# A change to a kernel

A Trainium2 kernel in Tile. Each change is traced through the code before it is run; then its result is given, and at the end why.

## The reference

~~~python
import jax, jax.numpy as jnp
from jax import lax
import numpy as np
D_MODEL = 1024
BATCH = 1
SEQ = 1024
DEPTH = 2
HEAD_DIM = 64
GRID_W = 64
D_FOURIER = D_MODEL // 4
D_LRU = 3 * D_MODEL // 8
D_NA = D_MODEL - D_FOURIER - D_LRU
D_MIX = D_FOURIER + D_LRU + D_NA
N_FOURIER_GROUPS = D_FOURIER // HEAD_DIM
N_LRU_HEADS = D_LRU // HEAD_DIM
N_NA_HEADS = D_NA // HEAD_DIM
D_IN = D_FOURIER + 2 * D_LRU + 3 * D_NA
CONV_W = 4
CONV_PAD_LEFT = 2
CONV_PAD_RIGHT = CONV_W - 1 - CONV_PAD_LEFT
LRU_C = 8.0
NA_KH = 8
NA_KW = 16
D_FF = -(-(8 * D_MODEL) // (3 * 256)) * 256
N_MOD = 6
EPS = 1e-6
kernel_name = "hybrid_fnet_rglru_natten_encoder"
def rms_norm(x, g):
    xf = x.astype(jnp.float32)
    y = xf * lax.rsqrt(jnp.mean(xf * xf, axis=-1, keepdims=True) + EPS)
    return (y * g.astype(jnp.float32)).astype(x.dtype)
def modulate(h, shift, scale):
    return h * (1 + scale[:, None, :]) + shift[:, None, :]
def fourier_mix(u, w_map):
    B, S, _ = u.shape
    ug = u.astype(jnp.float32).reshape(B, S, N_FOURIER_GROUPS, HEAD_DIM)
    f = jnp.real(jnp.fft.fft2(ug, axes=(1, 3), norm="ortho")).astype(u.dtype)
    y = jnp.einsum('bsgd,gde->bsge', f, w_map)
    return y.reshape(B, S, D_FOURIER)
def centred_depthwise_conv(u, w, b):
    S = u.shape[1]
    up = jnp.pad(u, ((0, 0), (CONV_PAD_LEFT, CONV_PAD_RIGHT), (0, 0)))
    y = sum(w[k] * up[:, k:k + S, :] for k in range(CONV_W))
    return y + b
def _linear_recurrence_combine(left, right):
    a_l, b_l = left
    a_r, b_r = right
    return a_l * a_r, a_r * b_l + b_r
def rg_lru_direction(u, w_a, b_a, w_x, b_x, lam, reverse):
    B, S, _ = u.shape
    uh = u.reshape(B, S, N_LRU_HEADS, HEAD_DIM)
    ra = jnp.einsum('bshd,hde->bshe', uh, w_a).reshape(B, S, D_LRU) + b_a
    rx = jnp.einsum('bshd,hde->bshe', uh, w_x).reshape(B, S, D_LRU) + b_x
    r = jax.nn.sigmoid(ra.astype(jnp.float32))
    i = jax.nn.sigmoid(rx.astype(jnp.float32))
    log_a = -LRU_C * r * jax.nn.softplus(-lam.astype(jnp.float32))
    a = jnp.exp(log_a)
    bterm = jnp.sqrt(-jnp.expm1(2.0 * log_a)) * (i * u.astype(jnp.float32))
    _, h = lax.associative_scan(_linear_recurrence_combine, (a, bterm), axis=1, reverse=reverse)
    return h
def neighbourhood_attention(q, k, v, rpb):
    B, S, H, dh = q.shape
    rows = S // GRID_W
    kh = min(NA_KH, rows)
    kw = NA_KW
    qg = q.reshape(B, rows, GRID_W, H, dh) * (HEAD_DIM ** -0.5)
    kg = k.reshape(B, rows, GRID_W, H, dh)
    vg = v.reshape(B, rows, GRID_W, H, dh)
    row_start = jnp.clip(jnp.arange(rows) - kh // 2, 0, rows - kh)
    cols = jnp.arange(GRID_W)
    col_start = jnp.clip(cols - kw // 2, 0, GRID_W - kw)
    col_idx = col_start[:, None] + jnp.arange(kw)[None, :]
    dc = col_idx - cols[:, None] + (NA_KW - 1)
    bias_c = rpb[:, :, dc]
    def one_row(r):
        rs = row_start[r]
        k_band = lax.dynamic_slice_in_dim(kg, rs, kh, axis=1)
        v_band = lax.dynamic_slice_in_dim(vg, rs, kh, axis=1)
        k_win = k_band[:, :, col_idx]
        v_win = v_band[:, :, col_idx]
        q_row = lax.dynamic_index_in_dim(qg, r, axis=1, keepdims=False)
        s = jnp.einsum('bqhd,brqkhd->bhqrk', q_row, k_win)
        dr = rs + jnp.arange(kh) - r + (NA_KH - 1)
        bias = jnp.transpose(bias_c[:, dr], (0, 2, 1, 3))
        s = s.astype(jnp.float32) + bias.astype(jnp.float32)
        p = jax.nn.softmax(s.reshape(B, H, GRID_W, kh * kw), axis=-1)
        p = p.reshape(B, H, GRID_W, kh, kw).astype(v.dtype)
        return jnp.einsum('bhqrk,brqkhd->bqhd', p, v_win)
    out = lax.map(one_row, jnp.arange(rows, dtype=jnp.int32))
    return jnp.transpose(out, (1, 0, 2, 3, 4)).reshape(B, S, H * dh)
def setup_inputs(seed: int = 0) -> dict:
    key = jax.random.key(seed)
    ks = jax.random.split(key, 24)
    f32 = jnp.float32
    def nrm(k, shape, scale):
        return jax.random.normal(k, shape, f32) * scale
    u = jax.random.uniform(ks[12], (DEPTH, 2, D_LRU), f32, minval=0.9, maxval=0.999)
    s = u ** (1.0 / LRU_C)
    lam = jnp.log(s) - jnp.log1p(-s)
    return {
        "x": nrm(ks[0], (BATCH, SEQ, D_MODEL), 1.0),
        "c": nrm(ks[1], (BATCH, D_MODEL), 1.0),
        "w_ada": nrm(ks[2], (DEPTH, D_MODEL, N_MOD * D_MODEL), 0.5 * D_MODEL ** -0.5),
        "b_ada": nrm(ks[3], (DEPTH, N_MOD * D_MODEL), 0.02),
        "g_mix": 1.0 + nrm(ks[4], (DEPTH, D_MODEL), 0.02),
        "g_ffn": 1.0 + nrm(ks[5], (DEPTH, D_MODEL), 0.02),
        "w_in": nrm(ks[6], (DEPTH, D_MODEL, D_IN), D_MODEL ** -0.5),
        "w_fourier": nrm(ks[7], (DEPTH, N_FOURIER_GROUPS, HEAD_DIM, HEAD_DIM), HEAD_DIM ** -0.5),
        "conv_w": nrm(ks[8], (DEPTH, CONV_W, D_LRU), 0.5),
        "conv_b": nrm(ks[9], (DEPTH, D_LRU), 0.02),
        "lru_w_a": nrm(ks[10], (DEPTH, 2, N_LRU_HEADS, HEAD_DIM, HEAD_DIM), HEAD_DIM ** -0.5),
        "lru_b_a": nrm(ks[11], (DEPTH, 2, D_LRU), 0.02),
        "lru_w_x": nrm(ks[13], (DEPTH, 2, N_LRU_HEADS, HEAD_DIM, HEAD_DIM), HEAD_DIM ** -0.5),
        "lru_b_x": nrm(ks[14], (DEPTH, 2, D_LRU), 0.02),
        "lru_lambda": lam,
        "na_rpb": nrm(ks[15], (DEPTH, N_NA_HEADS, 2 * NA_KH - 1, 2 * NA_KW - 1), 0.1),
        "w_out": nrm(ks[16], (DEPTH, D_MIX, D_MODEL), D_MIX ** -0.5),
        "w_ffn_gate": nrm(ks[17], (DEPTH, D_MODEL, D_FF), D_MODEL ** -0.5),
        "w_ffn_up": nrm(ks[18], (DEPTH, D_MODEL, D_FF), D_MODEL ** -0.5),
        "w_ffn_down": nrm(ks[19], (DEPTH, D_FF, D_MODEL), D_FF ** -0.5),
        "g_final": 1.0 + nrm(ks[20], (D_MODEL,), 0.02),
    }
def reference(x, c, w_ada, b_ada, g_mix, g_ffn, w_in, w_fourier, conv_w, conv_b,
              lru_w_a, lru_b_a, lru_w_x, lru_b_x, lru_lambda, na_rpb, w_out,
              w_ffn_gate, w_ffn_up, w_ffn_down, g_final):
    B, S, _ = x.shape
    c_act = jax.nn.silu(c)
    o1 = D_FOURIER
    o2 = o1 + D_LRU
    o3 = o2 + D_LRU
    o4 = o3 + D_NA
    o5 = o4 + D_NA
    for l in range(DEPTH):
        mod = c_act @ w_ada[l] + b_ada[l]
        sh1, sc1, gt1, sh2, sc2, gt2 = jnp.split(mod, N_MOD, axis=-1)
        h = modulate(rms_norm(x, g_mix[l]), sh1, sc1)
        p = h @ w_in[l]
        p_f, p_x, p_g = p[..., :o1], p[..., o1:o2], p[..., o2:o3]
        q = p[..., o3:o4].reshape(B, S, N_NA_HEADS, HEAD_DIM)
        k = p[..., o4:o5].reshape(B, S, N_NA_HEADS, HEAD_DIM)
        v = p[..., o5:].reshape(B, S, N_NA_HEADS, HEAD_DIM)
        y_f = fourier_mix(p_f, w_fourier[l])
        u = centred_depthwise_conv(p_x, conv_w[l], conv_b[l])
        h_fwd = rg_lru_direction(u, lru_w_a[l, 0], lru_b_a[l, 0], lru_w_x[l, 0],
                                 lru_b_x[l, 0], lru_lambda[l, 0], reverse=False)
        h_bwd = rg_lru_direction(u, lru_w_a[l, 1], lru_b_a[l, 1], lru_w_x[l, 1],
                                 lru_b_x[l, 1], lru_lambda[l, 1], reverse=True)
        y_l = jax.nn.gelu(p_g) * (h_fwd + h_bwd).astype(p_g.dtype)
        y_n = neighbourhood_attention(q, k, v, na_rpb[l])
        y = jnp.concatenate([y_f, y_l, y_n], axis=-1) @ w_out[l]
        x = x + gt1[:, None, :] * y
        h = modulate(rms_norm(x, g_ffn[l]), sh2, sc2)
        f = (jax.nn.silu(h @ w_ffn_gate[l]) * (h @ w_ffn_up[l])) @ w_ffn_down[l]
        x = x + gt2[:, None, :] * f
    return rms_norm(x, g_final)
_drawn_inputs = setup_inputs
def setup_inputs(seed=0):
    import zlib
    import numpy as np
    out = dict(_drawn_inputs(seed))
    spreads = {}
    factors = {'g_mix': 4.521,
     'g_ffn': 7.461,
     'lru_b_a': 8.0,
     'lru_b_x': 8.0,
     'na_rpb': 8.0,
     'g_final': 2.909}
    for name, (base, spread) in spreads.items():
        noise = np.random.default_rng([zlib.crc32(name.encode()), seed]).standard_normal(out[name].shape)
        drawn = base * np.exp(spread * noise) if base else spread * noise
        out[name] = __import__('jax').numpy.asarray(drawn.astype(out[name].dtype))
    for name, factor in factors.items():
        out[name] = (out[name] * factor).astype(out[name].dtype)
    return out
~~~

## The kernel

This version passes the check below. Parts that the changes do not touch are left out, as marked.

~~~python
import numpy as np
import concourse.bass as bass
import concourse.tile as tile
from concourse import mybir
F32 = mybir.dt.float32
F32R = mybir.dt.float32r
AF = mybir.ActivationFunctionType
ALU = mybir.AluOpType
P = 128
S = 1024
D = 1024
HALF = 512
DEPTH = 2
GW = 64
ROWS = 16
NFF = 22
FF_GROUPS = [(0, 8), (8, 15), (15, 22)]
NEG = -1.0e30
EPS = 1e-6
U = 1024
CONST = 900
T_F, T_X, T_G, T_Q, T_K = 0, 2, 5, 8, 11
V_GMIX, V_GFFN, V_CW, V_CB, V_BA, V_BX, V_LAM, V_ADA, V_N = 0, 8, 16, 28, 31, 37, 43, 49, 97
NS = ((0, 512), (512, 512))
FILL = (0, 1, 0, 1, 1, 1, 1)
TAIL = ((0, 512), (512, 256), (768, 256))
class Ring:
    def __init__(self, items):
        self.items = list(items)
        self.i = 0
    def __call__(self):
        r = self.items[self.i % len(self.items)]
        self.i += 1
        return r
def key_pairs(rp):
    if rp < 2:
        return 0, 4
    if rp > 5:
        return 4, 4
    return rp - 2, 5
class Trunk:
    def __init__(self, tc, sb, ps, dr, I, out):
        self.tc, self.nc, self.I, self.out = tc, tc.nc, I, out
        self.FA = sb.tile([P, 15 * U + CONST], F32, name="plain")
        self.RA = sb.tile([P, 20 * U], F32R, name="rounded")
        self.PS = ps.tile([P, 8, 512], F32, name="psum")
        self.xs = dr.tile([8, P, S], F32, name="xspill")
        self.X0 = 0
        self.WR = Ring((8 + i) * U for i in range(3))
        self.T0 = 11 * U
        self.M0 = 13 * U
        self.cptr = 15 * U
        self.WH = Ring((16 + 2 * i) * U for i in range(2))
        self.TR = Ring(self.T0 + i * HALF for i in range(4))
        self.ps_all = Ring(range(8))
        self.ps_mm = Ring([0, 1])
        self.steps = None
        self.bgn = 0
    def f(self, off, n, p0=0, p1=P):
        return self.FA[p0:p1, off:off + n]
    def const(self, n):
        o = self.cptr
        self.cptr += n
        assert self.cptr <= 15 * U + CONST
        return o
    def bank(self, b, n=512, p0=0, p1=P):
        return self.PS[p0:p1, b, :n]
    def x(self, k, n):
        c0, w = n
        return self.f(self.X0 + k * U + c0, w)
    def y(self, j, c0=0, n=S, p0=0, p1=P):
        return self.f(self.X0 + j * U + c0, n, p0, p1)
    def h(self, k, n, lo):
        o = (8 * lo + k) * U + n[0]
        return self.RA[:, o:o + n[1]]
    def mm(self, out, lhsT, rhs, start, stop):
        self.nc.tensor.matmul(out=out, lhsT=lhsT, rhs=rhs, start=start, stop=stop)
    def mm3(self, out, lh, ll, rh, rl, start, stop):
        self.mm(out, lh, rh, start, False)
        self.mm(out, lh, rl, False, False)
        self.mm(out, ll, rh, False, stop)
    def act(self, out, in_, func, **kw):
        self.nc.scalar.activation(out=out, in_=in_, func=func, **kw)
    def tt(self, out, a, b, op):
        self.nc.vector.tensor_tensor(out=out, in0=a, in1=b, op=op)
    def stt(self, out, a, s, b, op0, op1):
        self.nc.vector.scalar_tensor_tensor(out=out, in0=a, scalar=s, in1=b, op0=op0, op1=op1)
    def ts(self, out, a, s1, op0, s2=None, op1=None):
        kw = {} if op1 is None else dict(op1=op1)
        self.nc.vector.tensor_scalar(out=out, in0=a, scalar1=s1, scalar2=s2, op0=op0, **kw)
    def split(self, src, hi, lo):
        self.act(hi, src, AF.Copy)
        self.tt(lo, src, hi.bitcast(F32), ALU.subtract)
    def w_load(self, src, n):
        def go():
            raw, o = self.f(self.WR(), n), self.WH()
            hi, lo = self.RA[:, o:o + n], self.RA[:, o + U:o + U + n]
            self.nc.sync.dma_start(out=raw, in_=src)
            self.split(raw, hi, lo)
            return hi, lo
        return go
    def fetch(self):
        self.nxt = next(self.stream, None)
        if self.nxt is not None:
            self.nxtw = self.nxt[0]()
    def pull(self):
        fn, w = self.nxt[1], self.nxtw
        self.fetch()
        self.bg(self.bgn)
        yield from fn(w)
    def run(self, njobs):
        for _ in range(njobs):
            for _ in self.pull():
                pass
    def run_with(self, njobs, side, every):
        i = 0
        for _ in range(njobs):
            for _ in self.pull():
                i += 1
                if i % every == 0:
                    next(side, None)
    def pieces(self, njobs):
        for _ in range(njobs):
            yield from self.pull()
    def setup(self):
        nc = self.nc
        self.vec = self.const(2 * V_N + 8)
        self.ident = self.const(P)
        self.ones = self.const(P)
        self.mod = [self.const(48) for _ in range(DEPTH)]
        self.coef = [self.const(16) for _ in range(DEPTH)]
        self.lam8 = [self.const(12) for _ in range(DEPTH)]
        self.tiny = self.const(36)
        self.st = Ring(self.const(4) for _ in range(12))
        nc.scalar.dma_start(out=self.f(self.T0 + 3 * U, U, 0, 1), in_=self.I["c"])
        nc.scalar.dma_start(out=self.f(self.vec, 2 * V_N + 8), in_=self.I["vecs"])
        nc.scalar.dma_start(out=self.f(self.ident, P), in_=self.I["ident"])
        nc.vector.memset(self.f(self.ones, P), 1.0)
        self.epsc = self.const(1)
        self.dg3 = self.const(P)
        nc.vector.memset(self.f(self.epsc, 1), EPS)
        for i in range(2):
            self.mm(self.bank(i), self.f(self.ones, P, 0, 1), self.f(self.T0 + 3 * U + i * HALF, HALF, 0, 1), True, True)
    def silu_c(self):
        self.act(self.f(self.M0, U).rearrange("p (a b) -> p a b", a=2), self.PS[:, 0:2, :], AF.Silu)
    def v(self, l, j, n=1):
        return self.f(self.vec + l * V_N + j, n)
    def softplus(self, l):
        lam = self.v(l, V_LAM, 6)
        t = [self.f(self.tiny + 6 * i, 6) for i in range(6)]
        o = self.lam8[l]
        self.ts(t[0], lam, -1.0, ALU.mult)
        self.tt(t[1], lam, t[0], ALU.max)
        self.act(t[2], t[1], AF.Exp, scale=-1.0)
        self.ts(t[3], t[2], 2.0, ALU.add)
        self.nc.vector.reciprocal(out=t[3], in_=t[3])
        self.tt(t[2], t[2], t[3], ALU.mult)
        self.tt(t[3], t[2], t[2], ALU.mult)
        self.ts(t[4], t[3], 1.0 / 19, ALU.mult, 1.0 / 17, ALU.add)
        for q in (15, 13, 11, 9, 7, 5, 3, 1):
            self.tt(t[4], t[4], t[3], ALU.mult)
            self.ts(t[4], t[4], 1.0 / q, ALU.add)
        self.tt(t[4], t[4], t[2], ALU.mult)
        self.ts(t[0], t[0], 0.0, ALU.max)
        self.stt(t[4], t[4], 2.0, t[0], ALU.mult, ALU.add)
        self.ts(self.f(o, 6), t[4], 8.0, ALU.mult)
        self.ts(self.f(o + 6, 6), t[4], -8.0, ALU.mult)
    def mod_coef(self, l, which):
        sc = self.f(self.mod[l] + (8 if which == 0 else 32), 8)
        g = self.v(l, V_GMIX if which == 0 else V_GFFN, 8)
        self.stt(self.f(self.coef[l] + 8 * which, 8), sc, 1.0, g, ALU.add, ALU.mult)
    def matvec(self, raw, l, col):
        self.nc.vector.tensor_tensor_reduce(out=raw, in0=raw, in1=self.f(self.M0, U), op0=ALU.mult, op1=ALU.add,
                                            scale=1.0, scalar=0.0, accum_out=self.f(self.mod[l] + col, 1))
    def mod_steps(self, seq):
        raw = self.f(self.M0 + U, U)
        todo = [(l, c, j) for l, c in seq for j in range(8 * c, 8 * c + 8)]
        for i, (l, c, j) in enumerate(todo):
            self.nc.sync.dma_start(out=raw, in_=self.I["ada"][l, j])
            yield
            self.matvec(raw, l, j)
            if j % 8 == 7:
                m = self.f(self.mod[l] + 8 * c, 8)
                self.tt(m, m, self.v(l, V_ADA + 8 * c, 8), ALU.add)
    def bg(self, n):
        for _ in range(n):
            if self.steps is not None and next(self.steps, 0) == 0:
                self.steps = None
    def bg_all(self):
        while self.steps is not None:
            self.bg(1)
    def sumsq(self, n, k, acc, s, eng):
        if k == 0:
            self.act(acc, self.x(k, n), AF.Square)
        else:
            self.act(s, self.x(k, n), AF.Square)
            eng.tensor_tensor(out=acc, in0=acc, in1=s, op=ALU.add)
    def rstd(self, n, acc, ss, bank, eng=None):
        for k in range(8):
            self.sumsq(n, k, acc, ss[k % 2], eng or self.nc.vector)
        yield
        self.rstd_end(n, acc, bank)
    def rstd_end(self, n, acc, bank):
        b = self.bank(bank, n[1])
        self.mm(b, self.f(self.ones, P), acc, True, True)
        self.act(acc, b, AF.Sqrt, scale=1.0 / D, bias=self.f(self.epsc, 1))
        self.nc.vector.reciprocal(out=acc, in_=acc)
    def h_tile(self, l, which, n, k, t, rs, eng=None):
        (eng or self.nc.vector).tensor_tensor(out=t, in0=self.x(k, n), in1=rs, op=ALU.mult)
        self.h_mod(l, which, n, k, t)
    def h_mod(self, l, which, n, k, t):
        hi, lo = self.h(k, n, 0), self.h(k, n, 1)
        kw = dict(scale=self.f(self.coef[l] + 8 * which + k, 1), bias=self.f(self.mod[l] + 24 * which + k, 1))
        self.act(hi, t, AF.Identity, **kw)
        self.act(t, t, AF.Identity, **kw)
        self.tt(lo, t, hi.bitcast(F32), ALU.subtract)
    def norm(self, l, which, n, bank, eng=None):
        acc = self.f(self.T0 + n[0], HALF)
        ts = [self.f(self.T0 + HALF * i, HALF) for i in (2, 3)]
        yield from self.rstd(n, acc, ts, bank, eng)
        for k in range(8):
            self.h_tile(l, which, n, k, ts[k % 2], acc, eng)
        yield
    def proj(self, w, n, bank, evac):
        b = self.bank(bank)
        for k in range(8):
            c = slice(k * P, k * P + P)
            self.mm3(b, w[0][:, c], w[1][:, c], self.h(k, n, 0), self.h(k, n, 1), k == 0, k == 7)
            if k == 7:
                evac(b)
            yield
    def jobs(self):
        for l in range(DEPTH):
            yield from self.mix_jobs(l)
            yield from self.ffn_jobs(l)
    def w_in_job(self, l, t, ns, banks, evac):
        def fn(w):
            for n in ns:
                yield from self.proj(w, n, banks(), lambda b, n=n: evac(t, n, b))
        return self.w_load(self.I["w_in"][l, t], U), fn
    def mix_jobs(self, l):
        job = lambda t, ns: self.w_in_job(l, t, ns, self.ps_mm, self.evac_tile)
        if l:
            for n in NS:
                for t in (T_X, T_X + 1, T_X + 2, T_G):
                    yield job(t, (n,))
            for t in (T_G + 1, T_G + 2):
                yield job(t, NS)
        for t in (T_F, T_F + 1)[l == 0:]:
            yield job(t, NS)
        yield from self.v_jobs(l)
        qk = lambda t, s, bk: self.w_in_job(l, t, NS, bk, self.qk_evac(s))
        yield qk(T_Q, 0.125, self.ps_mm)
        yield from self.dft_jobs(l)
        yield qk(T_K, 1.0, self.ps_mm)
        for pr in (1, 2):
            yield qk(T_Q + pr, 0.125, Ring([0]))
            yield qk(T_K + pr, 1.0, Ring([0]))
        yield from self.w_out_jobs(l)
    def evac_tile(self, t, n, b):
        j = t if t < T_X else (t + 3 if t < T_G else t - 3)
        self.act(self.y(j, *n), b, AF.Copy)
    def start(self):
        nc, l = self.nc, 0
        A, B = NS
        xq = iter([(n, k) for n in NS for k in range(8)])
        def load_x(cnt):
            for _ in range(cnt):
                n, k = next(xq)
                nc.sync.dma_start(out=self.x(k, n), in_=self.I["xT"][k, :, n[0]:n[0] + n[1]])
        tiles = (T_X, T_X + 1, T_X + 2, T_G, T_G + 1, T_G + 2, T_F)
        NT = len(tiles)
        NW = NT * P
        with self.tc.tile_pool(name="start", bufs=1) as pool:
            WT = pool.tile([P, 12 * NW], F32R, name="startw")
            AT = pool.tile([P, 5 * U], F32, name="starta")
            raws = Ring([AT[:, i * U:(i + 1) * U] for i in range(5)] + [self.f(self.M0 + U, U)])
            wts = []
            acc, accb = [self.f(self.T0 + HALF * i, HALF) for i in range(2)]
            ts = [self.f(self.T0 + HALF * i, HALF) for i in (2, 3)]
            tb = [AT[:, i * HALF:(i + 1) * HALF] for i in range(4)]
            b1 = self.f(self.tiny, 8)
            def fetch(k):
                rs = [raws() for _ in range(2)]
                for i in range(2):
                    nc.sync.dma_start(out=rs[i], in_=self.I["ada"][0, 8 * (1 - i) + k])
                raw = self.f(self.WR(), NW)
                nc.sync.dma_start(out=raw, in_=self.I["w_in0"][k])
                return rs, raw
            def prep(k, rs, raw):
                if k < 2:
                    o = self.WH.items[k]
                    hi, lo = self.RA[:, o:o + NW], self.RA[:, o + NW:o + 2 * NW]
                else:
                    o = (k - 2) * 2 * NW
                    hi, lo = WT[:, o:o + NW], WT[:, o + NW:o + 2 * NW]
                wts.append((hi, lo))
                self.matvec(rs[0], 0, 8 + k)
                self.matvec(rs[1], 0, k)
                self.stt(self.f(self.coef[0] + k, 1), self.f(self.mod[0] + 8 + k, 1), b1[:, k:k + 1],
                         self.v(0, V_GMIX + k, 1), ALU.add, ALU.mult)
                m = self.f(self.mod[0] + k, 1)
                self.tt(m, m, self.v(0, V_ADA + k, 1), ALU.add)
                if k == 0:
                    self.rstd_end(A, acc, 7)
                self.split(raw, hi, lo)
            def prods(n, k, i, b):
                hi, lo = wts[k]
                c = slice(i * P, i * P + P)
                self.mm3(self.bank(b), hi[:, c], lo[:, c], self.h(k, n, 0), self.h(k, n, 1), k == 0, k == 7)
                if k == 7:
                    self.evac_tile(tiles[i], n, self.bank(b))
            with self.tc.manual_schedule(engines={mybir.EngineType.DVE, mybir.EngineType.Activation,
                                                  mybir.EngineType.Pool}):
                load_x(8)
                for q in range(8):
                    self.sumsq(A, q, acc, ts[q % 2], nc.vector)
                    if q == 3:
                        self.silu_c()
                self.ts(b1, self.v(0, V_ADA + 8, 8), 1.0, ALU.add)
                got = [fetch(0), fetch(1), fetch(2)]
                load_x(4)
                for k in range(10):
                    if k < 8:
                        prep(k, *got[k])
                        if k < 5:
                            got.append(fetch(k + 3))
                        if k == 0:
                            load_x(4)
                        self.h_tile(0, 0, A, k, ts[k % 2], acc, nc.gpsimd if k else nc.vector)
                    if 3 <= k < 7:
                        for q in (2 * k - 6, 2 * k - 5):
                            self.sumsq(B, q, accb, ts[q % 2], nc.gpsimd)
                    if k >= 2:
                        if k == 9:
                            for q in range(3):
                                self.h_tile(0, 0, B, q, tb[q % 4], accb, nc.gpsimd)
                        for i in range(NT):
                            prods(A, k - 2, i, i)
                        if k == 7:
                            self.rstd_end(B, accb, 7)
                for q in range(3, 8):
                    self.h_tile(0, 0, B, q, tb[q % 4], accb, nc.gpsimd)
            self.steps = self.mod_steps([(0, 2), (0, 4), (0, 3)])
            for k in range(8):
                for i in range(2):
                    prods(B, k, i, (7, 0)[i])
            self.softplus(0)
            self.softplus(1)
            for i in range(2, NT - 2):
                for k in range(8):
                    prods(B, k, i, i - 1)
            for k in range(8):
                if k == 2:
                    self.fetch()
                for i in range(NT - 2, NT):
                    prods(B, k, i, i - 1)
    def lru_conv(self, l, j):
        px = self.y(5 + j)
        u = self.f(self.T0 + (j % 2) * U, S)
        cw = lambda k: self.v(l, V_CW + k * 3 + j, 1)
        self.act(u, px, AF.Identity, scale=cw(2), bias=self.v(l, V_CB + j, 1))
        for k, s in ((0, -2), (1, -1), (3, 1)):
            a, b = max(0, -s), S - max(0, s)
            self.stt(u[:, a:b], px[:, a + s:b + s], cw(k), u[:, a:b], ALU.mult, ALU.add)
        return u
    def lru(self, l, RT, FT):
        nc = self.nc
        R = lambda i, c0, n: RT[:, i * U + c0:i * U + c0 + n]
        F = lambda i: FT[:, i * U:(i + 1) * U]
        banks = Ring([2, 4])
        for j in range(3):
            u = self.lru_conv(l, j)
            raw = self.f(self.WR(), HALF)
            nc.sync.dma_start(out=raw, in_=self.I["lru_w"][l, j])
            self.split(raw, R(2, 0, HALF), R(2, HALF, HALF))
            self.split(u, R(0, 0, S), R(1, 0, S))
            yield
            for d in range(2):
                for q in range(2):
                    b0 = banks()
                    w = (2 * d + q) * P
                    for n in NS:
                        self.mm3(self.bank(b0 + n[0] // HALF), R(2, w, P), R(2, HALF + w, P),
                                 R(0, *n), R(1, *n), True, True)
                    self.act(F(2 * d + q).rearrange("p (a b) -> p a b", a=2), self.PS[:, b0:b0 + 2, :], AF.Sigmoid,
                             bias=self.v(l, (V_BX if q else V_BA) + 3 * d + j, 1))
                    if d == 0 or q == 0:
                        yield
            for d in range(2):
                nc.gpsimd.tensor_tensor(out=F(2 * d + 1), in0=F(2 * d + 1), in1=u, op=ALU.mult)
            for d in range(2):
                self.act(F(4 + d), F(2 * d), AF.Tanh, scale=self.f(self.lam8[l] + 3 * d + j, 1))
            for d in range(2):
                self.act(F(2 * d), F(2 * d), AF.Exp, scale=self.f(self.lam8[l] + 6 + 3 * d + j, 1))
            sq = F(6)
            for d in range(2):
                self.act(sq, F(2 * d), AF.Square)
                self.stt(F(4 + d), sq, 1.0, F(4 + d), ALU.add, ALU.mult)
            for d in range(2):
                self.act(F(4 + d), F(4 + d), AF.Sqrt)
            for d in range(2):
                a, i, t = F(2 * d), F(2 * d + 1), F(4 + d)
                self.tt(i, i, t, ALU.mult)
                if d:
                    a, i, t = a[:, ::-1], i[:, ::-1], t[:, ::-1]
                nc.vector.tensor_tensor_scan(out=t, data0=a, data1=i, initial=0.0, op0=ALU.mult, op1=ALU.add)
            self.tt(self.y(5 + j), F(4), F(5), ALU.add)
    def lru_end(self):
        for j in range(3):
            self.act(self.y(2 + j), self.y(2 + j), AF.Gelu_apprx_tanh)
            self.tt(self.y(2 + j), self.y(2 + j), self.y(5 + j), ALU.mult)
    def v_jobs(self, l):
        banks = [6, 7, 0, 1]
        for n in NS:
            for kp in range(4):
                def fn(w, n=n, kp=kp):
                    for kk in range(2):
                        k = 2 * kp + kk
                        o = slice(kk * 384, kk * 384 + 384)
                        for c in range(4):
                            cc = slice(c * P, c * P + P)
                            self.mm3(self.bank(banks[c], 384), self.h(k, n, 0)[:, cc], self.h(k, n, 1)[:, cc],
                                     w[0][:, o], w[1][:, o], k == 0, k == 7)
                            if k == 7:
                                v0 = (4 * (n[0] // HALF) + c) * 768
                                self.split(self.bank(banks[c], 384), self.V[:, v0:v0 + 384],
                                           self.V[:, v0 + 384:v0 + 768])
                            yield
                yield self.w_load(self.I["wv"][l, kp], 768), fn
    def fourier_z(self, l, ZT, CT, pool):
        nc = self.nc
        self.ZT = ZT
# ... lines 434 to 436 left out
        nc.scalar.dma_start(out=self.f(cs, 2 * P), in_=self.I["chan"])
        nc.gpsimd.dma_start(out=alt, in_=self.I["alt"])
        self.fst = [self.st() for _ in range(2)]
        bds = []
        for t in range(2):
# ... lines 442 to 444 left out
            bd = cs + 256 * (1 + t)
            bds.append(bd)
            nc.vector.memset(self.f(bd, 2 * P), 0.0)
            ue, uo = self.f(self.T0 + t * U, HALF), self.f(self.T0 + t * U + HALF, HALF)
            nc.vector.tensor_copy(out=ue[:, 0:1], in_=u[:, 0:1])
            nc.vector.memset(uo[:, 0:1], 0.0)
            rev = u[:, S - 1:HALF:-1]
            self.tt(ue[:, 1:], u[:, 1:HALF], rev, ALU.add)
            self.tt(uo[:, 1:], u[:, 1:HALF], rev, ALU.subtract)
            st = self.fst[t]
            for i in range(2):
                nc.vector.tensor_reduce(out=self.f(st + i, 1), in_=u[:, i::2], axis=mybir.AxisListType.X,
                                        op=ALU.add)
            self.tt(self.f(st, 1), self.f(st, 1), self.f(st + 1, 1), ALU.subtract)
        yield
        for t in range(2):
            wf, bd = cs + 768 + 64 * t, bds[t]
            for i in range(2):
                self.mm(self.PS[:, 2 + t, i * 64:i * 64 + 64], self.f(cs + i * P, P), self.f(wf, 64), True, True)
            for i in range(2):
                for e in range(2):
                    p0, p1 = 64 * e, 64 * e + 64
                    nc.vector.tensor_copy(out=self.f(bd + i * P + 64 * e, 64, p0, p1),
                                          in_=self.PS[p0:p1, 2 + t, i * 64:i * 64 + 64])
        yield
        for t in range(2):
            u, bd, st = self.y(t), bds[t], self.fst[t]
            for i in range(2):
                w = self.f(self.T0 + t * U + i * HALF, HALF)
                b = 4 + i
                for c in range(4):
                    self.mm(self.PS[:, b, c * P:c * P + P], w[:, c * P:c * P + P],
                            self.f(bd + i * P, P), True, True)
                z = (2 * t + i) * U
                self.split(self.bank(b), ZT[:, z:z + HALF], ZT[:, z + HALF:z + U])
            b = 2 + t
            self.mm(self.PS[0:1, b, 0:P], u[:, HALF:HALF + 1], self.f(bd, P), True, True)
            self.mm(self.PS[:, b, P:P + 1], self.f(bd, P), self.f(st, 1), True, True)
            z5 = HALF + 2 * t * P
            self.split(self.PS[0:1, b, 0:P], CT[0:1, z5:z5 + P], CT[0:1, z5 + P:z5 + 2 * P])
            nc.vector.tensor_copy(out=self.f(st + 1, 1), in_=self.PS[:, b, P:P + 1])
            yield
    def dft_jobs(self, l):
        banks = [[4, 5], [6, 7]]
        for c in range(4):
            def fn(w, c=c):
                for t in range(2):
                    for i in range(2):
                        z, b = (2 * t + i) * U + c * P, self.bank(banks[t][i])
                        o = slice(i * HALF, i * HALF + HALF)
                        self.mm3(b, self.ZT[:, z:z + P], self.ZT[:, z + HALF:z + HALF + P], w[0][:, o], w[1][:, o],
                                 c == 0, c == 3 and i == 1)
                        yield
                    if c == 3:
                        A, B = [self.bank(x) for x in banks[t]]
                        z5, alt = HALF + 2 * t * P, self.CT[0:1, 0:HALF]
                        self.mm(A, self.CT[0:1, z5:z5 + P], alt, False, False)
                        self.mm(A, self.CT[0:1, z5 + P:z5 + 2 * P], alt, False, True)
                        y = self.y(t)
                        tmp = self.f(self.T0 + t * U, HALF)
                        self.act(tmp, B, AF.Copy)
                        self.tt(y[:, :HALF], A, tmp, ALU.subtract)
                        self.tt(y[:, S - 1:HALF:-1], A[:, 1:], tmp[:, 1:], ALU.add)
                        self.nc.vector.tensor_copy(out=y[:, HALF:HALF + 1], in_=self.f(self.fst[t] + 1, 1))
            yield self.w_load(self.I["dft"][c], U), fn
    def qk_evac(self, scale):
        st = {}
        def evac(t, n, b):
            if n[0] == 0:
                self.qk[t] = st[t] = self.QK()
            o = st[t] + n[0]
            hi, lo = self.QT[:, o:o + n[1]], self.QT[:, o + U:o + U + n[1]]
            self.act(hi, b, AF.Copy, scale=scale)
            self.stt(lo, b, scale, hi.bitcast(F32), ALU.mult, ALU.subtract)
        return evac
    def attention_setup(self, RT, FT):
        self.RT = RT
        self.PT = Ring(U * i for i in range(2))
        self.BI = Ring([self.T0, self.T0 + 1536])
        o = self.T0 + 3072
        self.pfree = [(FT[:, i * 640:(i + 1) * 640], self.f(o + 640 + i * P, P)) for i in range(3)]
        self.pfree.append((self.f(o, 640), self.f(self.dg3, P)))
        self.SB = Ring([2, 4])
        self.TB = Ring([6, 7])
        self.bias = {}
    def bias_load(self, l, head):
        if head < 6 and head not in self.bias:
            self.bias[head] = self.BI()
            self.nc.scalar.dma_start(out=self.f(self.bias[head], 1536), in_=self.I["bias"][l, head])
    def scores(self, head, rp):
        pr, hd = head // 2, head % 2
        p0, p1 = 64 * hd, 64 * hd + 64
        r = lambda o, n: self.QT[p0:p1, o:o + n]
        qo, ko = self.qk[T_Q + pr], self.qk[T_K + pr]
        kp0, nk = key_pairs(rp)
        b0 = self.SB()
        nn, w = (1, 512) if nk == 4 else (2, 320)
        q0 = rp * P
        for i in range(nn):
            k0 = kp0 * P + i * w
            self.mm3(self.PS[:, b0 + i, :w], r(qo + q0, P), r(qo + U + q0, P),
                     r(ko + k0, w), r(ko + U + k0, w), True, True)
        return self.PS[:, b0:b0 + nn, :w]
    def softmax(self, head, rp, sps):
        nc = self.nc
        kp0, nk = key_pairs(rp)
        off = 2 * kp0 - 2 * rp
        bo = self.bias[head] + ((off + 6) * GW if nk == 4 else (18 + off) * GW)
        n = nk * P
        slot = self.pfree.pop(0)
        pt, dg = slot[0][:, :n], slot[1]
        st = self.st()
        sc = lambda i: self.f(st + i, 1)
        a = 1 if nk == 4 else 2
        nc.vector.tensor_tensor_reduce(
            out=pt.rearrange("p (a b) -> p a b", a=a), in0=sps,
            in1=self.f(bo, n).rearrange("p (a b) -> p a b", a=a),
# ... lines 562 to 567 left out
    def transposes(self, units, kp):
        tb = self.TB()
        us = [i for i, u in enumerate(units) if u[0] <= kp < u[0] + u[1]]
        a, b = us[0] * P, (us[-1] + 1) * P
        for i in us:
            k0, nk, pt, dg, _ = units[i]
            self.mm(self.PS[:, tb, i * P:i * P + P], pt[:, (kp - k0) * P:(kp - k0 + 1) * P], dg, True, True)
        po = self.PT()
        ph, pl = self.RT[:, po:po + b - a], self.RT[:, po + HALF:po + HALF + b - a]
        self.split(self.PS[:, tb, a:b], ph, pl)
        return a, b, ph, pl
# ... lines 579 to 636 left out
    def mix(self, l, nb):
# ... lines 638 to 640 left out
        with tc.tile_pool(name=f"v{l}", bufs=1) as vp:
            self.V = vp.tile([P, 6 * U], F32R, name=f"v{l}")
            with tc.tile_pool(name=f"lru{l}", bufs=1) as pool:
                RT = pool.tile([P, 3 * U], F32R, name=f"lr{l}")
                FT = pool.tile([P, 7 * U], F32, name=f"lf{l}")
# ... lines 646 to 663 left out
            with tc.tile_pool(name=f"qk{l}", bufs=1) as qp:
                self.QT = qp.tile([P, 6 * U], F32R, name=f"qk{l}")
                self.QK = Ring(2 * U * i for i in range(3))
                self.qk = {}
                with tc.tile_pool(name=f"fo{l}", bufs=1) as pool:
                    fz = self.fourier_z(l, pool.tile([P, 4 * U], F32R, name=f"fz{l}"), self.QT[:, 4 * U:5 * U], pool)
# ... lines 670 to 680 left out
                with tc.tile_pool(name=f"at{l}", bufs=1) as pool:
                    self.attention_setup(pool.tile([P, 2 * U], F32R, name=f"ar{l}"),
                                         pool.tile([P, 2 * U], F32, name=f"af{l}"))
# ... lines 684 to 689 left out
        def take(g, n):
            for _ in range(n):
                if next(g, 0) == 0:
                    pass
        def drain(g):
            for _ in g:
                pass
# ... lines 697 to 720 left out
    def y_split(self, j):
        self.split(self.y(j), self.RA[:, j * U:(j + 1) * U], self.RA[:, (8 + j) * U:(9 + j) * U])
    def x_load(self, l, m):
        src = self.I["xT"] if l == 0 else self.xs
        self.nc.gpsimd.dma_start(out=self.f(self.X0 + m * U, U), in_=src[m])
    def add_x(self, l, m, n, b, mod):
        self.stt(self.x(m, n), b, self.f(self.mod[l] + mod + m, 1), self.x(m, n), ALU.mult, ALU.add)
    def w_out_part(self, l, m, n, k0, k1, banks):
        def fn(w):
            b = self.bank(banks())
            for k in range(k0, k1):
                c = slice((k - k0) * P, (k - k0 + 1) * P)
                self.mm3(b, w[0][:, c], w[1][:, c], self.h(k, n, 0), self.h(k, n, 1), k == k0, k == k1 - 1)
                if k == k1 - 1:
                    self.add_x(l, m, n, b, 16)
                yield
        return self.w_load(self.I["w_out"][l, m, :, k0 * P:k1 * P], (k1 - k0) * P), fn
    def w_out_jobs(self, l):
        A, B = NS
# ... lines 740 to 744 left out
        def fn(w):
            for m, n in [(m, A) for m in range(7)] + [(0, B), (1, B)]:
                b = self.bank(self.ps_all())
                c = slice(m * P, m * P + P)
                self.mm3(b, w[0][:, c], w[1][:, c], self.h(7, n, 0), self.h(7, n, 1), True, True)
                self.add_x(l, m, n, b, 16)
                yield
# ... lines 752 to 754 left out
    def w_out(self, l):
        A, B = NS
# ... lines 757 to 771 left out
        def gate(w):
            for n in ns:
                def ev(b, n=n):
                    gs[n] = b
                yield from self.proj(w, n, self.ps_all(), ev)
        def up(w):
            for n in ns:
                def ev(b, n=n):
                    t = self.f(self.TR(), HALF)
                    self.act(t, gs[n], AF.Silu)
                    self.tt(t, b, t, ALU.mult)
                    o = 2 * i * U + n[0]
                    self.split(t, self.A[:, o:o + HALF], self.A[:, o + U:o + U + HALF])
                yield from self.proj(w, n, self.ps_all(), ev)
# ... lines 786 to 860 left out
    def final(self, n, i):
        w = n[1]
        acc = self.f(self.T0 + n[0], w)
        ss = [self.f(self.T0 + U + (2 * i + j) * 256 if w == 256 else self.T0 + U + j * HALF, w) for j in range(2)]
        yield from self.rstd(n, acc, ss, self.ps_all())
        for k in range(8):
            self.stt(self.x(k, n), self.x(k, n), self.f(self.vec + 2 * V_N + k, 1), acc, ALU.mult, ALU.mult)
            (self.nc.sync if i == len(TAIL) - 1 else self.nc.gpsimd).dma_start(
                out=self.out[k, :, n[0]:n[0] + w], in_=self.x(k, n))
        yield
    def main(self):
        self.setup()
        self.stream = self.jobs()
        nb = None
        for l in range(DEPTH):
            self.mix(l, nb)
            nb = self.w_out(l)
            with self.tc.tile_pool(name=f"ff{l}", bufs=1) as pool:
                self.A = pool.tile([P, 16 * U], F32R, name=f"a{l}")
                nb = self.ffn(l, nb)
def hybrid_trunk_kernel(tc, I, out):
    with tc.tile_pool(name="sb", bufs=1) as sb, \
            tc.tile_pool(name="ps", bufs=1, space=bass.MemoryType.PSUM) as ps, \
            tc.tile_pool(name="dr", bufs=1, space=bass.MemoryType.DRAM) as dr:
        with tc.manual_schedule(engines={mybir.EngineType.PE}):
            Trunk(tc, sb, ps, dr, I, out).main()
def _constants():
    n = np.arange(512)
    ang = 2.0 * np.pi * ((n[:, None] * n[None, :]) % 1024) / 1024.0
    dft = np.concatenate([np.cos(ang), np.sin(ang)], 1).astype(np.float32).reshape(4, 128, 1024)
    d = np.arange(64)
    a6 = 2.0 * np.pi * ((d[:, None] * d[None, :]) % 64) / 64.0
    chan = np.zeros((128, 256), np.float32)
    for i, t in enumerate((np.cos(a6), np.sin(a6))):
        for e in range(2):
            chan[64 * e:64 * e + 64, 128 * i + 64 * e:128 * i + 64 * e + 64] = t / 256.0
    alt = np.where(np.arange(512) % 2 == 0, 1.0, -1.0).astype(np.float32)[None]
    return dict(dft=dft, chan=chan, alt=alt, ident=np.eye(128, dtype=np.float32))
# ... lines 899 to 913 left out
def _tiles(w, nt):
    w = w.reshape(w.shape[0], 8, 128, nt, 128)
    return w.transpose(0, 3, 2, 1, 4).reshape(w.shape[0], nt, 128, 1024)
def _layout(i):
    a = {k: np.asarray(v) for k, v in i.items()}
    L = DEPTH
# ... lines 920 to 942 left out
        w_in0=np.concatenate([w_in[0, :, 256:1024], w_in[0, :, :128]], -1).reshape(8, 128, 896),
# ... lines 944 to 955 left out
def kernel(**inputs):
# ... lines 957 to 959 left out
    arrays, I = {}, {}
    for name, a in _layout(inputs).items():
        a = np.ascontiguousarray(a)
        arrays[f"in_{name}"] = a
        I[name] = nc.dram_tensor(f"in_{name}", a.shape, mybir.dt.from_np(a.dtype), kind="ExternalInput").ap()
    out = nc.dram_tensor("out_0", (8, 128, S), F32, kind="ExternalOutput").ap()
# ... lines 966 to 970 left out
~~~

## The check

Each version is built for the chip and then run in the instruction-level simulator with its race detector on. The run must end, and the outputs must be finite and agree with the reference within bounds. A version can fail by a data race, a semaphore race, a deadlock, NaN or inf, wrong values, a read of memory that it has not written, or a refusal by the build. The simulator fills memory that was never written with NaN and refuses most reads of bytes that still belong to an earlier tile. Tile gives a tile its slot at its first write; tiles of one tag take their slots in the order in which the code first writes them, while other ready work may be reordered; a deadlock over slots is found when the kernel is built.

## Change 1, to the kernel above

~~~diff
--- before.py
+++ after.py
@@ -139,10 +139,12 @@
         self.epsc = self.const(1)
         self.dg3 = self.const(P)
         nc.vector.memset(self.f(self.epsc, 1), EPS)
+        row = self.f(self.T0 + 3 * U, U, 0, 1)
+        self.act(row, row, AF.Silu)
         for i in range(2):
-            self.mm(self.bank(i), self.f(self.ones, P, 0, 1), self.f(self.T0 + 3 * U + i * HALF, HALF, 0, 1), True, True)
-    def silu_c(self):
-        self.act(self.f(self.M0, U).rearrange("p (a b) -> p a b", a=2), self.PS[:, 0:2, :], AF.Silu)
+            self.mm(self.bank(i), self.f(self.ones, P, 0, 1), row[:, i * HALF:(i + 1) * HALF], True, True)
+    def spread_c(self):
+        self.nc.vector.tensor_copy(out=self.f(self.M0, U).rearrange("p (a b) -> p a b", a=2), in_=self.PS[:, 0:2, :])
     def v(self, l, j, n=1):
         return self.f(self.vec + l * V_N + j, n)
     def softplus(self, l):
@@ -195,9 +197,9 @@
         else:
             self.act(s, self.x(k, n), AF.Square)
             eng.tensor_tensor(out=acc, in0=acc, in1=s, op=ALU.add)
-    def rstd(self, n, acc, ss, bank, eng=None):
+    def rstd(self, n, acc, ss, bank):
         for k in range(8):
-            self.sumsq(n, k, acc, ss[k % 2], eng or self.nc.vector)
+            self.sumsq(n, k, acc, ss[k % 2], self.nc.vector)
         yield
         self.rstd_end(n, acc, bank)
     def rstd_end(self, n, acc, bank):
@@ -205,21 +207,21 @@
         self.mm(b, self.f(self.ones, P), acc, True, True)
         self.act(acc, b, AF.Sqrt, scale=1.0 / D, bias=self.f(self.epsc, 1))
         self.nc.vector.reciprocal(out=acc, in_=acc)
-    def h_tile(self, l, which, n, k, t, rs, eng=None):
-        (eng or self.nc.vector).tensor_tensor(out=t, in0=self.x(k, n), in1=rs, op=ALU.mult)
-        self.h_mod(l, which, n, k, t)
-    def h_mod(self, l, which, n, k, t):
+    def h_tile(self, l, which, n, k, t, rs):
+        self.tt(t, self.x(k, n), rs, ALU.mult)
+        self.h_act(l, which, n, k, t)()
+    def h_act(self, l, which, n, k, t):
         hi, lo = self.h(k, n, 0), self.h(k, n, 1)
         kw = dict(scale=self.f(self.coef[l] + 8 * which + k, 1), bias=self.f(self.mod[l] + 24 * which + k, 1))
         self.act(hi, t, AF.Identity, **kw)
         self.act(t, t, AF.Identity, **kw)
-        self.tt(lo, t, hi.bitcast(F32), ALU.subtract)
-    def norm(self, l, which, n, bank, eng=None):
+        return lambda: self.tt(lo, t, hi.bitcast(F32), ALU.subtract)
+    def norm(self, l, which, n, bank):
         acc = self.f(self.T0 + n[0], HALF)
         ts = [self.f(self.T0 + HALF * i, HALF) for i in (2, 3)]
-        yield from self.rstd(n, acc, ts, bank, eng)
+        yield from self.rstd(n, acc, ts, bank)
         for k in range(8):
-            self.h_tile(l, which, n, k, ts[k % 2], acc, eng)
+            self.h_tile(l, which, n, k, ts[k % 2], acc)
         yield
     def proj(self, w, n, bank, evac):
         b = self.bank(bank)
@@ -274,20 +276,21 @@
         with self.tc.tile_pool(name="start", bufs=1) as pool:
             WT = pool.tile([P, 12 * NW], F32R, name="startw")
             AT = pool.tile([P, 5 * U], F32, name="starta")
-            raws = Ring([AT[:, i * U:(i + 1) * U] for i in range(5)] + [self.f(self.M0 + U, U)])
+            raws = Ring([AT[:, i * U:(i + 1) * U] for i in range(4)] + [self.f(self.M0 + U, U)])
+            sq = [AT[:, 4 * U + i * HALF:4 * U + (i + 1) * HALF] for i in range(2)]
             wts = []
             acc, accb = [self.f(self.T0 + HALF * i, HALF) for i in range(2)]
             ts = [self.f(self.T0 + HALF * i, HALF) for i in (2, 3)]
             tb = [AT[:, i * HALF:(i + 1) * HALF] for i in range(4)]
             b1 = self.f(self.tiny, 8)
             def fetch(k):
+                raw = self.f(self.WR(), NW)
+                nc.sync.dma_start(out=raw, in_=self.I["w_in0"][k])
                 rs = [raws() for _ in range(2)]
                 for i in range(2):
                     nc.sync.dma_start(out=rs[i], in_=self.I["ada"][0, 8 * (1 - i) + k])
-                raw = self.f(self.WR(), NW)
-                nc.sync.dma_start(out=raw, in_=self.I["w_in0"][k])
                 return rs, raw
-            def prep(k, rs, raw):
+            def split_w(k):
                 if k < 2:
                     o = self.WH.items[k]
                     hi, lo = self.RA[:, o:o + NW], self.RA[:, o + NW:o + 2 * NW]
@@ -295,15 +298,17 @@
                     o = (k - 2) * 2 * NW
                     hi, lo = WT[:, o:o + NW], WT[:, o + NW:o + 2 * NW]
                 wts.append((hi, lo))
+                self.split(got[k][1], hi, lo)
+            def coef(k):
+                rs = got[k][0]
                 self.matvec(rs[0], 0, 8 + k)
                 self.matvec(rs[1], 0, k)
                 self.stt(self.f(self.coef[0] + k, 1), self.f(self.mod[0] + 8 + k, 1), b1[:, k:k + 1],
                          self.v(0, V_GMIX + k, 1), ALU.add, ALU.mult)
                 m = self.f(self.mod[0] + k, 1)
                 self.tt(m, m, self.v(0, V_ADA + k, 1), ALU.add)
-                if k == 0:
-                    self.rstd_end(A, acc, 7)
-                self.split(raw, hi, lo)
+            def mult(n, k, t, rs, eng):
+                eng.tensor_tensor(out=t, in0=self.x(k, n), in1=rs, op=ALU.mult)
             def prods(n, k, i, b):
                 hi, lo = wts[k]
                 c = slice(i * P, i * P + P)
@@ -313,34 +318,46 @@
             with self.tc.manual_schedule(engines={mybir.EngineType.DVE, mybir.EngineType.Activation,
                                                   mybir.EngineType.Pool}):
                 load_x(8)
+                got = [fetch(0), fetch(1)]
+                load_x(4)
+                got.append(fetch(2))
+                load_x(4)
                 for q in range(8):
                     self.sumsq(A, q, acc, ts[q % 2], nc.vector)
                     if q == 3:
-                        self.silu_c()
+                        self.spread_c()
                 self.ts(b1, self.v(0, V_ADA + 8, 8), 1.0, ALU.add)
-                got = [fetch(0), fetch(1), fetch(2)]
-                load_x(4)
+                split_w(0)
+                coef(0)
+                self.rstd_end(A, acc, 7)
+                mult(A, 0, ts[0], acc, nc.vector)
                 for k in range(10):
+                    if k < 7:
+                        mult(A, k + 1, ts[(k + 1) % 2], acc, nc.gpsimd)
                     if k < 8:
-                        prep(k, *got[k])
+                        lo = self.h_act(0, 0, A, k, ts[k % 2])
+                        if k < 7:
+                            split_w(k + 1)
+                        lo()
                         if k < 5:
                             got.append(fetch(k + 3))
-                        if k == 0:
-                            load_x(4)
-                        self.h_tile(0, 0, A, k, ts[k % 2], acc, nc.gpsimd if k else nc.vector)
-                    if 3 <= k < 7:
-                        for q in (2 * k - 6, 2 * k - 5):
-                            self.sumsq(B, q, accb, ts[q % 2], nc.gpsimd)
+                        if k < 7:
+                            coef(k + 1)
+                    if 2 <= k < 6:
+                        for q in (2 * k - 4, 2 * k - 3):
+                            self.sumsq(B, q, accb, sq[q % 2], nc.gpsimd)
+                    if k == 9:
+                        for q in range(3):
+                            mult(B, q, tb[q % 4], accb, nc.gpsimd)
+                            self.h_act(0, 0, B, q, tb[q % 4])()
                     if k >= 2:
-                        if k == 9:
-                            for q in range(3):
-                                self.h_tile(0, 0, B, q, tb[q % 4], accb, nc.gpsimd)
                         for i in range(NT):
                             prods(A, k - 2, i, i)
-                        if k == 7:
-                            self.rstd_end(B, accb, 7)
+                    if k == 7:
+                        self.rstd_end(B, accb, 7)
                 for q in range(3, 8):
-                    self.h_tile(0, 0, B, q, tb[q % 4], accb, nc.gpsimd)
+                    mult(B, q, tb[q % 4], accb, nc.gpsimd)
+                    self.h_act(0, 0, B, q, tb[q % 4])()
             self.steps = self.mod_steps([(0, 2), (0, 4), (0, 3)])
             for k in range(8):
                 for i in range(2):
~~~

### Trace

1. The diff, hunk by hunk.
- `setup`: `row` is `FA[0:1, 14U:15U]`. A Silu runs in place on it, then two matmuls spread it into banks 0 and 1. `spread_c` copies those banks to `M0` on VectorE, replacing `silu_c`.
- `rstd`, `h_tile` and `norm` lose `eng`; `h_mod` becomes `h_act`, which returns a deferred subtract.
- `start`: `raws` goes from six items to five (`AT` items 0 to 3, plus `M0 + U`). `sq` takes `AT[:, 4U:5U]` as two halves.
- `fetch`: the weight DMA now comes before the two `ada` DMAs.
- `prep` is divided into `split_w` and `coef`, and `mult` is new.
- Schedule: all three first fetches move ahead of the sums of squares. Multiplies run one step ahead, splits and `coef(k + 1)` move into step k, `sumsq(B)` moves to k = 2..5, and `rstd_end(B)` stays at k = 7.

2. Setup. The scalar queue's DMA fills `f(self.T0 + 3 * U, U, 0, 1)` with `c`, which is the same range as `row`. The Silu reads and writes that one partition. The matmuls take K = 1, M = 128, N = 512 from fp32 operands on partition 0, each filling one bank. Silu before the spread equals spread before Silu, as the ones row only copies. The dependency tracking of Tile orders DMA, activation and matmul.

3. `spread_c` reads `self.PS[:, 0:2, :]` on VectorE, which the Trainium skill's PSUM page allows, and writes fp32 to SBUF at 13U..14U. Its call at q == 3 precedes the first `matvec`, which reads `M0`. Banks 0 and 1 are next written by `prods(A, 0, 0, 0)` and `prods(A, 0, 1, 1)` at k = 2, later in trace order. Closed.

4. Removed `eng` and `h_mod`: does a caller still use them? Printed callers in `start` are rewritten, and `rstd` in `final` passes four arguments. Callers in the left-out lines of `ffn`, `w_out` and `mix` are not visible, so nothing rests on them.

5. New names. `split_w` and `coef` close over `got`, which is assigned before `split_w(0)` runs. `sq`, `mult` and `h_act` are defined before use. `h_act(...)()` completes all three writes.

6. Does the weight ring hold? `WR` has three items, at 8U, 9U and 10U. Fetches 0, 1, 2 take them. `fetch(3)` is traced at k = 0 after `split_w(1)`, and reuses the 8U item, whose reader `split_w(0)` has passed. At k = 4, `fetch(7)` takes the item of fetch 4, read by `split_w(4)` at k = 3. Closed.

7. Does the `ada` ring hold? Each fetch calls `raws()` twice, with five items:
- `fetch(0)`: items 0 and 1, holding `ada[0, 8]` and `ada[0, 0]`.
- `fetch(1)`: items 2 and 3, holding `ada[0, 9]` and `ada[0, 1]`.
- `fetch(2)`: items 4 and 0, holding `ada[0, 10]` and `ada[0, 2]`.
`got.append(fetch(2))` is traced before the sums of squares, and `coef(0)` only after them. So `AT[:, 0:U]` is written with `ada[0, 2]` while `ada[0, 8]` has not been read.

8. Can something let `coef(0)` see the older bytes? `AT` is a single tile, and the ring only gives ranges of it, so no slot wait protects an item. The dependencies follow the traced order: DMA of `ada[0, 8]`, DMA of `ada[0, 2]`, then `self.matvec(rs[0], 0, 8 + k)`. The DMAs are ordered as write after write, and the matvec as read after the last write. The read is therefore well ordered, with no race, and takes the wrong row. `mod[0] + 8` gets the dot product of row 2, for every partition of scale tile 0.

9. Continuing: that `matvec` writes its product in place (`out=raw`), so item 0 now holds `ada[0, 2] * silu(c)`. `coef(2)` later reads item 0 as its `rs[1]` and multiplies by silu(c) a second time, so the shift of tile 2 is wrong too.

10. A middle trip. At k = 0, `fetch(3)` takes items 1 and 2. Item 1 was consumed by `coef(0)`, but item 2 still holds `ada[0, 9]` for `coef(1)`, traced just after the fetch. It becomes `ada[0, 3]`, so the scale of tile 1 is wrong. At k = 1, `fetch(4)` takes items 3 and 4; item 4 is `ada[0, 10]`, due in `coef(2)`, also lost. At k = 4, `fetch(7)` takes items 4 and 0; item 0 holds fetch 5's `ada[0, 13]`, needed by `coef(5)` traced right after. Three fetches stay outstanding, needing six items. The old ring had six items and consumed fetch k before fetch k + 3.

11. Size of the error. `w_ada` entries have scale 0.5 / sqrt(1024), and silu(c) has magnitude of order a half, so a scale entry varies by a few tenths about zero before the added 1. Replacing it by another row's value shifts `coef[0]` by a comparable fraction across tiles, which are then multiplied by `g_mix` near 4.5. All values stay finite: the substituted rows are ordinary weights.

12. Remaining places: `ts`. `mult(A, k + 1)` writes `ts[(k + 1) % 2]`, whose last reader is the subtract `lo()` of step k - 1. `h_act(k)` uses the other half. `sumsq(B)` uses `sq` at `AT[:, 4U:5U]`, no longer in `raws`, and covers q = 0..7 over k = 2..5. Closed.

13. `tb` covers `AT[:, 0:2U]`, items 0 and 1, first written at k = 9. The last reader there is `coef(7)` at k = 6. Closed.

14. PSUM: `rstd_end(A)` and `rstd_end(B)` use bank 7 while `prods(A)` uses banks 0 to 6. The matmuls of A step k - 2 read an `h` completed at step k - 2. In-order engines follow the traced order, with every producer traced before its consumer, so no cycle appears. The new GpSimd operands are all in SBUF.

15. Weighing. The ring overrun of steps 7 to 10 is met on every schedule, since it is fixed in traced order and correctly synchronised. It leaves finite, wrong scale and shift coefficients in layer 0, and these feed the whole first mixing block. The unseen callers of step 4 are only a possible build refusal. The forecast is wrong values.

Verdict before the run: it gives wrong values (chance of passing: 2 in 100).

### Result

The version gave wrong values.

~~~text
output 0 (1, 1024, 1024): relative error 8.678e-01 (under 2e-2 is asked for); farthest at (0, 484, 600): 11.509540557861328 for -11.705972671508789
~~~

## Trying a fix

Steps 7 to 10 found it: five `raws` items cannot hold three outstanding fetches, so wrong `ada` rows enter `coef[0]` and `mod[0]`, giving output 0's relative error 8.678e-01. A repair must consume `coef(k)` before `fetch(k + 2)`; reordering keeps `sq` and takes no further SBUF.

~~~diff
--- before.py
+++ after.py
@@ -321,5 +321,4 @@
                 got = [fetch(0), fetch(1)]
                 load_x(4)
-                got.append(fetch(2))
                 load_x(4)
                 for q in range(8):
@@ -330,4 +329,5 @@
                 split_w(0)
                 coef(0)
+                got.append(fetch(2))
                 self.rstd_end(A, acc, 7)
                 mult(A, 0, ts[0], acc, nc.vector)
@@ -340,8 +340,8 @@
                             split_w(k + 1)
                         lo()
+                        if k < 7:
+                            coef(k + 1)
                         if k < 5:
                             got.append(fetch(k + 3))
-                        if k < 7:
-                            coef(k + 1)
                     if 2 <= k < 6:
                         for q in (2 * k - 4, 2 * k - 3):
~~~

After `coef(k + 1)`, only fetches k + 2 and k + 3 are outstanding, four of five items. `fetch(k + 3)` takes the second item of fetch k and the first of fetch k + 1, both consumed. The weight item was read by `split_w(k)`, and each `got[k]` still exists before use. No space is added. The later DMAs wait only on earlier work, so no cycle forms; a fault hidden by the wrong numbers is the remaining risk. Chance of passing: 93 in 100.

The patched version passed the check.

The run confirms that reordering alone clears the wrong values; the patched version was not run on a chip. The patch cures the fault: each row is read before its item is refilled. The cause's "must consume `coef(k)` before `fetch(k + 2)`" holds only while `raws` has five items; a sixth would also serve. Given up: `fetch(2)` no longer precedes the sums of squares, and later weight DMAs are traced after a `coef` too, though `WR` did not need that.

## Why change 1 failed

The rule is in the code: `Ring` only cycles offsets, and Tile orders accesses as traced, so a well-ordered read still takes the wrong row. In the passing kernel before the change, `raws` had six items, and `prep(k, *got[k])` stood before `got.append(fetch(k + 3))`. A chip would be harmed too, since the traced program itself reads the wrong data; not run there.

The trace in hindsight. Step 7 decided it, by listing the items of the first three fetches against the place of `coef(0)`; step 8 explained why no race is reported, and steps 9 and 10 followed the loss into later trips. Step 4 left the unprinted callers of `rstd`, `h_tile` and `norm` open; the version built and ran to a comparison, and the patched version passed, so that doubt is settled. The weight ring, `ts` and `tb` closures of steps 6, 12 and 13 agree with the code.

To carry over. When a change takes an item out of a hand-made ring or moves fetches ahead of their readers, check every item, in the prologue and in the loop: count the items taken in traced order from its own taking up to its last reader, its own included, and see that the count does not exceed the ring's length. Automatic ordering inside one tile keeps such an overwrite free of races and still wrong.
